# A change to a kernel

A Trainium2 kernel in raw Bass. Each change is traced through the code before it is run; then its result is given, and at the end why.

## The inputs

From the reference program:

~~~python
D_MODEL = 1024
BATCH = 1
SEQ = 128
DEPTH = 2
DEC_BATCH = 1
DEC_SEQ = 1024
PAST_LEN = 128
GRID_W = 64
N_EVEN = (DEPTH + 1) // 2
N_ODD = DEPTH // 2
ATT_WIDTH = D_MODEL // 2
POOL_WIDTH = D_MODEL - ATT_WIDTH
ATT_HEADS = 4
ATT_DH = ATT_WIDTH // (2 * ATT_HEADS)
ATT_DV = 2 * ATT_DH
Q_BLOCK = 128
ROPE_BASE = 10000.0
POOL_WINDOWS = (2, 4, 8, 16)
POOL_GROUP = POOL_WIDTH // len(POOL_WINDOWS)
GLA_HEADS = 4
GLA_DK_TOTAL = D_MODEL // 2
GLA_DV_TOTAL = D_MODEL
GLA_DK = GLA_DK_TOTAL // GLA_HEADS
GLA_DV = GLA_DV_TOTAL // GLA_HEADS
GATE_RANK = 16
GATE_TEMP = 16.0
CHUNK = 64
ODD_IN = 2 * GLA_DK_TOTAL + 2 * GLA_DV_TOTAL + 2 * GATE_RANK
FFN_HIDDEN = ((8 * D_MODEL + 3 * 256 - 1) // (3 * 256)) * 256
EPS = 1e-6
kernel_name = "hybrid_diffattn_pool_gla_prefix_dit_step"
F32 = jnp.float32
_drawn_inputs = setup_inputs
def setup_inputs(seed: int = 0) -> dict:
    key = jax.random.key(seed)
    ks = jax.random.split(key, 32)
    def nrm(k, shape, scale):
        return jax.random.normal(k, shape, F32) * scale
    D = D_MODEL
    return {
        "x_prompt": nrm(ks[0], (BATCH, SEQ, D), 1.0),
        "x_sample": nrm(ks[1], (DEC_BATCH, DEC_SEQ, D), 1.0),
        "c": nrm(ks[2], (DEC_BATCH, D), 1.0),
        "cache_attn_k": nrm(ks[3], (DEC_BATCH, N_EVEN, PAST_LEN, ATT_HEADS, 2, ATT_DH), 1.0),
        "cache_attn_v": nrm(ks[4], (DEC_BATCH, N_EVEN, PAST_LEN, ATT_HEADS, ATT_DV), 1.0),
        "state_gla": nrm(ks[5], (DEC_BATCH, N_ODD, 2, GLA_HEADS, GLA_DK, GLA_DV), 0.5),
        "c_ctx": nrm(ks[6], (D,), 1.0),
        "norm1_g": 1.0 + nrm(ks[7], (DEPTH, D), 0.05),
        "norm2_g": 1.0 + nrm(ks[8], (DEPTH, D), 0.05),
        "w_mod": nrm(ks[9], (DEPTH, D, 6 * D), 0.5 * D ** -0.5),
        "b_mod": nrm(ks[10], (DEPTH, 6 * D), 0.02),
        "w_in_even": nrm(ks[11], (N_EVEN, D, 3 * ATT_WIDTH + POOL_WIDTH), D ** -0.5),
        "lam_params": nrm(ks[12], (N_EVEN, 4, ATT_DH), 0.1),
        "subln_g": 1.0 + nrm(ks[13], (N_EVEN, ATT_WIDTH), 0.05),
        "w_pool": nrm(ks[14], (N_EVEN, len(POOL_WINDOWS), POOL_GROUP, POOL_GROUP), POOL_GROUP ** -0.5),
        "pool_scale": 1.0 + nrm(ks[15], (N_EVEN, POOL_WIDTH), 0.1),
        "w_out_even": nrm(ks[16], (N_EVEN, D, D), D ** -0.5),
        "w_in_odd": nrm(ks[17], (N_ODD, D, ODD_IN), D ** -0.5),
        "w_gate_up": nrm(ks[18], (N_ODD, 2, GATE_RANK, GLA_DK_TOTAL), GATE_RANK ** -0.5),
        "b_gate": nrm(ks[19], (N_ODD, 2, GLA_DK_TOTAL), 0.1),
        "gla_norm_g": 1.0 + nrm(ks[20], (N_ODD, GLA_DV_TOTAL), 0.05),
        "w_out_odd": nrm(ks[21], (N_ODD, GLA_DV_TOTAL, D), GLA_DV_TOTAL ** -0.5),
        "w_ffn_in": nrm(ks[22], (DEPTH, D, 2 * FFN_HIDDEN), D ** -0.5),
        "w_ffn_out": nrm(ks[23], (DEPTH, FFN_HIDDEN, D), FFN_HIDDEN ** -0.5),
        "final_g": 1.0 + nrm(ks[24], (D,), 0.05),
    }
def setup_inputs(seed=0):
    import zlib
    import numpy as np
    out = dict(_drawn_inputs(seed))
    spreads = {}
    factors = {'cache_attn_k': 5.096,
     'cache_attn_v': 4.338,
     'state_gla': 8.0,
     'lam_params': 3.79,
     'subln_g': 3.496,
     'pool_scale': 2.696,
     'gla_norm_g': 5.919,
     'norm2_g': 2.883}
    for name, (base, spread) in spreads.items():
        noise = np.random.default_rng([zlib.crc32(name.encode()), seed]).standard_normal(out[name].shape)
        drawn = base * np.exp(spread * noise) if base else spread * noise
        out[name] = jnp.asarray(drawn.astype(out[name].dtype))
    for name, factor in factors.items():
        out[name] = (out[name] * factor).astype(out[name].dtype)
    return out
~~~

## The kernel

This version passes the check below. Parts that the changes do not touch are left out, as marked.

~~~python
from contextlib import ExitStack
import concourse.bass as bass
from concourse import mybir
F32 = mybir.dt.float32
F32R = mybir.dt.float32r
U32 = mybir.dt.uint32
ALU = mybir.AluOpType
ACT = mybir.ActivationFunctionType
AX_X = mybir.AxisListType.X
P = 128
D = 1024
KT = D // P
# ... lines 13 to 15 left out
NC = 3
CW = T // NC
# ... lines 18 to 31 left out
PADW = PAD + CTX + 2 * PAD + LAT + PAD
# ... lines 33 to 43 left out
def build(nc, inp, out):
    base = (nc.sbuf_base + 63) // 64 * 64
    def at(name, shape, dtype, offset):
        return nc.alloc_sbuf_tensor_at(name, shape, dtype, offset=base + offset)
    XB = 4 * KT * T
    C0 = 6656
    HH0, HL0, X0, W0 = C0, C0 + XB, C0 + 2 * XB, C0 + 3 * XB
# ... lines 51 to 62 left out
    ones = const("ones", [P, P])
# ... lines 64 to 114 left out
    def scale_columns(dve, n):
        kind = (SCALE1, SCALE2)[n % 2]
        dve.scalar_tensor_tensor(out=amod[:, n], in0=mod[:, n // 2, kind * KT:(kind + 1) * KT, :], scalar=1.0,
                                 in1=gnorm[:, n].unsqueeze(2).broadcast_to([P, KT, 2]), op0=ALU.add, op1=ALU.mult)
    mod_flat = mod[:].rearrange("p l m v -> p (l m) v")
    bmod_flat = bmod[:].rearrange("p l m -> p (l m)")
    class ModulationBeside:
        def __init__(self, sem, k, ps, offset, small, m0, tiles, scales=(), junk=None):
            self.m0, self.tiles, self.scales = m0, tiles, scales
            self.wmt = [at(f"wmt{k}_{j}", [P, D], F32, offset + j * 4 * D) for j in range(2)]
            self.silu_row = at(f"silu_row{k}", [P, 2, D], F32, offset + 8 * D)
            self.acc = at(f"macc{k}", [P, 4, 2], F32, small)
            assert tiles % 4 == 0 and max(small + 32, offset + 16 * D) <= END
            self.row_in, self.row_silu = sem("row_in"), sem("row_silu")
            self.wmt_in, self.wmt_used = [sem(f"wmt_in{j}") for j in range(2)], sem("wmt_used")
            self.mod_taken = sem("mod_taken")
            if ps is None:
                self.unused = at(f"munused{k}", [P, D], F32, junk)[:]
            else:
                self.unused = ps[:, 6:8].rearrange("p b n -> p (b n)")
# ... lines 135 to 143 left out
        def multiply(self, dve, n):
# ... lines 145 to 154 left out
            if n % 4 == 3:
                group = slice(self.m0 + n - 3, self.m0 + n + 1)
                dve.wait_ge(self.wmt_used, 2 * n + 2)
                dve.tensor_tensor(mod_flat[:, group], self.acc[:], bmod_flat[:, group].unsqueeze(2).broadcast_to([P, 4, 2]),
                                  ALU.add).then_inc(self.mod_taken, 1)
        def finish(self, dve):
            if self.scales:
                dve.wait_ge(self.mod_taken, self.tiles // 4)
            for n in self.scales:
                scale_columns(dve, n)
    def product(pe, acc, w_hi, w_lo, in_hi, in_lo, first, last, resumed=False):
        pe.matmul(acc, w_hi, in_hi, start=first, stop=False, skip_group_check=resumed)
# ... lines 167 to 178 stand in the diff
            added = 0
            self.place, self.adds = {}, {}
            for e, (ft, c) in enumerate(order):
                if c in self.adds:
                    added += 1
                self.adds[c] = added
                self.place[ft, c] = (e, None if self.first(ft, c) else added - 1)
        def first(self, ft, c):
# ... lines 187 to 195 stand in the diff
            if a is None or (ft, c) in self.order[len(self.order) - self.direct:]:
                return
# ... lines 198 to 204 stand in the diff
            mm = pe.matmul(bank, ones[:], self.stat[:, c], start=True, stop=not direct)
# ... lines 206 to 212 stand in the diff
            self.power(act, c)
        def logarithm(self, act, c, bank):
            act.wait_ge(self.averaged, c + 1)
            act.activation(self.stat[:, c], bank, ACT.Ln, bias=eps[:], scale=1.0 / D).then_inc(self.logged, 1)
        def power(self, act, c):
            act.wait_ge(self.logged, c + 1)
            act.activation(self.stat[:, c], self.stat[:, c], ACT.Exp, scale=-0.5).then_inc(self.rooted, 1)
        def scale(self, dve, c, kk):
            if kk == 0:
                dve.wait_ge(self.rooted, c + 1)
            for cols, v in pieces[c]:
                loc = slice(cols.start - c * CW, cols.stop - c * CW)
                last = dve.scalar_tensor_tensor(out=hl_f32[:, kk, cols], in0=x[:, kk, cols], scalar=amod[:, self.n, kk, v:v + 1],
                                                in1=self.stat[:, c, loc], op0=ALU.mult, op1=ALU.mult)
            last.then_inc(self.scaled, 1)
        def high_part(self, act, c, kk):
            act.wait_ge(self.scaled, KT * c + kk + 1)
            for cols, v in pieces[c]:
                last = act.activation(hh[:, kk, cols], hl_f32[:, kk, cols], ACT.Identity,
                                      bias=mod[:, self.layer, self.shift * KT + kk, v:v + 1])
            last.then_inc(self.high, 1)
        def low_part(self, dve, c, kk):
            dve.wait_ge(self.high, KT * c + kk + 1)
            for cols, v in pieces[c]:
                last = dve.scalar_tensor_tensor(out=hl[:, kk, cols], in0=hl_f32[:, kk, cols],
                                                scalar=mod[:, self.layer, self.shift * KT + kk, v:v + 1],
                                                in1=hh[:, kk, cols].bitcast(F32), op0=ALU.add, op1=ALU.subtract)
            last.then_inc(self.low, 1)
        def scale_final(self, dve, c, kk):
            if kk == 0:
                dve.wait_ge(self.rooted, c + 1)
            dve.scalar_tensor_tensor(out=hl_f32[:, kk, cs[c]], in0=x[:, kk, cs[c]], scalar=gnorm[:, self.n, kk:kk + 1],
                                     in1=self.stat[:, c], op0=ALU.mult, op1=ALU.mult).then_inc(self.scaled, 1)
# ... lines 246 to 253 left out
    class FirstGlaHead:
        def __init__(self):
            TB = 4 * T
            self.q_t = at("first_q_t", [P, 2, T], F32, W0 + 16 * TB)
            self.qk = at("first_qk", [P, 2, T], F32, W0 + 18 * TB)
            self.k_t = at("first_k_t", [P, 2, T], F32, W0 + 2 * TB)
            self.decay = at("first_decay", [P, 2, NCHUNK], F32, W0 + 20 * TB + 16 * P)
# ... lines 261 to 265 left out
        def load(self, sp):
            for dst, j, done in ((self.q_t, 6, self.sums_in), (self.qk, 0, self.qk_in)):
                sp.dma_start(dst[:], gla_dram[j:j + 2].rearrange("m p t -> p m t")).then_inc(done, 16)
# ... lines 269 to 290 left out
    class OddProjection:
# ... lines 292 to 298 left out
        def __init__(self, sem, k, ps, w_dram, ffn):
            self.ps, self.w_dram, self.ffn, self.norm = ps, w_dram, ffn, None
            WB = 4 * D
            o = W0
            self.raw = [at(f"oraw{k}_{j}", [P, D], F32, o + j * WB) for j in range(2)]
            self.ex_raw = at(f"exraw{k}", [P, KT * DH], F32, o + 2 * WB)
            self.ex_hi = at(f"exhi{k}", [P, KT, DH], F32R, o + 2 * WB + 4 * KT * DH)
            self.ex_lo = at(f"exlo{k}", [P, KT, DH], F32R, o + 2 * WB + 8 * KT * DH)
            self.whi = at(f"owhi{k}", [P, self.NB, KT, P], F32R, W0 + 6 * WB)
            self.wlo = at(f"owlo{k}", [P, self.NB, KT, P], F32R, W0 + 10 * WB)
            o = W0 + 14 * WB
            self.turn = at(f"turn{k}", [P, 2, T], F32, o)
            self.turn_flat = self.turn[:].rearrange("p j t -> p (j t)")
            self.gd = at(f"gd{k}", [DH, T], F32, o + 8 * T)
            self.up = at(f"up{k}", [48, HEADS, P], F32, o + 12 * T)
            assert 12 * T + 4 * HEADS * P <= 4 * WB
            o = W0 + 18 * WB
            self.mods = ModulationBeside(lambda name: sem("odd_" + name), f"{k}_odd", None, o, o + 20 * D, 8 * KT, 24, (3,), junk=o + 16 * D)
            self.z = at(f"z{k}", [P, 2, T], F32, X0)
            self.soft = at(f"soft{k}", [P, 2, T], F32, X0 + 8 * T)
            self.decay_sum = at(f"decay_sum{k}", [P, 2, T], F32, X0 + 16 * T)
            self.scan_mask = at(f"scan_mask{k}", [P, T], F32, X0 + 24 * T)
            self.w_in = [sem(f"ow_in{j}") for j in range(2)]
            self.w_high, self.w_low, self.used_part = sem("ow_high"), sem("ow_low"), sem("used_part")
            self.copied, self.silu_out = sem("copied"), sem("silu_out")
            self.tile_out, self.sums_out = [sem(f"tile_out{j}") for j in range(2)], sem("sums_out")
            self.extra_in, self.extra_high_done, self.extra_low_done = sem("extra_in"), sem("extra_high"), sem("extra_low")
            self.extra_mm, self.extra_out = sem("extra_mm"), sem("extra_out")
            self.up_in, self.mask_in, self.spilled = sem("up_in"), sem("mask_in"), sem("spilled")
            self.z_done, self.z_out = sem("z_done"), sem("z_out")
            self.soft_step, self.gate_sum, self.scanned = sem("soft_step"), sem("gate_sum"), sem("scanned")
            self.head = first_gla_head
            self.head.begin(sem)
# ... lines 332 to 344 left out
        def sync(self, sp):
# ... lines 346 to 377 left out
            for c in range(NC):
                sp.wait_ge(self.ffn["added"], self.ffn["before_last"] + KT * (c + 1))
# ... lines 380 to 424 left out
        def scalar(self, act):
# ... lines 426 to 435 left out
            def softplus(h):
# ... lines 437 to 442 left out
                act.activation(self.soft[:], self.soft[:], ACT.Ln, bias=ones[:, 0:1]).then_inc(self.soft_step, 1)
# ... lines 444 to 480 left out
        def tensor(self, pe, mean_bank):
# ... lines 482 to 491 left out
            def first_pair():
                pe.wait_ge(self.extra_low_done, 1)
                pe.wait_ge(self.ffn["added"], self.ffn["before_last"] + NC * KT)
# ... lines 495 to 551 left out
        def vector(self, dve):
            def gate_sums(h):
# ... lines 554 to 560 left out
                dve.tensor_tensor_scan(self.decay_sum[:, 0], self.scan_mask[:], self.z[:, 0], 0.0, ALU.mult,
                                       ALU.add).then_inc(self.scanned, 1)
                dve.tensor_tensor_scan(self.decay_sum[:, 1, ::-1], self.scan_mask[:], self.z[:, 1, ::-1], 0.0, ALU.mult,
                                       ALU.add).then_inc(self.scanned, 1)
# ... lines 565 to 609 left out
    class OutWeights:
        place = (0, 1, 2, 1, 2, 0, 1, 2)
        tile_ahead = {3: 1, 4: 2, 5: 0, 6: 3, 7: 4}
        def __init__(self, name, w_dram, raw_off, first_off, over_raw_in=False):
            self.over_raw_in = over_raw_in
            def sem(what):
                semaphores.append(nc.alloc_semaphore(f"{name}_{what}"))
                return semaphores[-1]
            WB = 4 * D
            self.w_dram = w_dram
            self.raw = [at(f"{name}_raw{j}", [P, D], F32, raw_off + j * WB) for j in range(2)]
            off = [first_off, W0 + 18 * WB, W0 + 20 * WB]
            self.whi = [at(f"{name}_whi{j}", [P, KT, P], F32R, off[j]) for j in range(3)]
            self.wlo = [at(f"{name}_wlo{j}", [P, KT, P], F32R, off[j] + WB) for j in range(3)]
            self.w_in, self.w_high, self.w_low = [sem(f"w_in{j}") for j in range(2)], sem("w_high"), sem("w_low")
# ... lines 625 to 639 left out
    class LastHead:
# ... lines 641 to 644 left out
        def __init__(self, o_tok, esum, ss, rinv, oscale, half):
            self.o_tok, self.esum, self.ss, self.rinv, self.oscale, self.half = o_tok, esum, ss, rinv, oscale, half
            self.blocks = (range(0, 4), range(4, 8), range(8, 9))
# ... lines 648 to 651 left out
        def bank(self, b):
# ... lines 653 to 655 left out
        def scales(self, pool):
# ... lines 657 to 661 left out
            pool.tensor_scalar(self.oscale, self.oscale, 1.0 / P, EPS, ALU.mult, ALU.add).then_inc(self.scale_step, 1)
# ... lines 663 to 671 left out
        def turn(self, pe, b):
# ... lines 673 to 676 left out
            for j, t in enumerate(self.blocks[b]):
                mm = pe.transpose(self.bank(b)[:, j * P:(j + 1) * P], self.o_tok[:, t], ident[:])
            mm.then_inc(self.turned, 1)
        def high(self, act, b):
            act.wait_ge(self.turned, b + 1)
            act.activation(o_hi[HEADS - 1][:, self.cols(b)], self.bank(b), ACT.Copy,
                           scale=subg[:, HEADS - 1:HEADS]).then_inc(self.o_high, 1)
        def low(self, dve, b):
            dve.wait_ge(self.o_high, b + 1)
            dve.scalar_tensor_tensor(out=o_lo[HEADS - 1][:, self.cols(b)], in0=self.bank(b), scalar=subg[:, HEADS - 1:HEADS],
# ... lines 687 to 698 left out
    class LastGlaHead:
# ... lines 700 to 704 left out
        def __init__(self, o_tok, ss, rstd, half):
            self.o_tok, self.ss, self.rstd, self.half = o_tok, ss, rstd, half
            self.blocks = (range(0, 4), range(4, 8), range(8, 9))
# ... lines 708 to 714 left out
        def scales(self, pool):
            pool.tensor_scalar(self.rstd, self.ss, DK_SCALE * DK_SCALE / (2 * P), EPS, ALU.mult, ALU.add).then_inc(self.rooted, 1)
# ... lines 717 to 720 left out
        def turn(self, pe, b):
            j, blocks, cols, bank = self.part(b)
# ... lines 723 to 726 left out
            for i, t in enumerate(blocks):
                mm = pe.transpose(bank[:, i * P:(i + 1) * P], self.o_tok[:, t, j * P:(j + 1) * P], ident[:])
            mm.then_inc(self.turned, 1)
        def finish(self, dve, b):
            j, blocks, cols, bank = self.part(b)
            tile = self.first + j
            dve.wait_ge(self.turned, b + 1)
            dve.scalar_tensor_tensor(out=hl_f32[:, tile, cols], in0=bank, scalar=vnorm[:, tile:tile + 1],
                                     in1=hh_f32[:, tile, cols], op0=ALU.mult, op1=ALU.mult).then_inc(self.finished, 1)
        def high(self, act, b):
            j, blocks, cols, bank = self.part(b)
            act.wait_ge(self.finished, b + 1)
            act.activation(hh[:, self.first + j, cols], hl_f32[:, self.first + j, cols], ACT.Copy).then_inc(self.o_high, 1)
        def low(self, dve, b):
            j, blocks, cols, bank = self.part(b)
# ... lines 742 to 756 left out
    def trunk(layer, weights, residual, in_hi, in_lo, first_mod, MODS, scales=(), odd=None, result=None, pending=None):
        s, sem, ps, k = stage()
        N = FFN_PAIRS
        LAST = KT - 2
        with s:
            WB = 4 * D
            raw_in = at(f"raw_in{k}", [P, 2, 2 * D], F32, W0)
            wi_hi = at(f"wi_hi{k}", [P, 2, 2, KT, P], F32R, W0 + 6 * WB)
            wi_lo = at(f"wi_lo{k}", [P, 2, 2, KT, P], F32R, W0 + 10 * WB)
            wo_hi = at(f"wo_hi{k}", [P, 2, 2, KT // 2, P], F32R, W0 + 14 * WB)
            wo_lo = at(f"wo_lo{k}", [P, 2, 2, KT // 2, P], F32R, W0 + 16 * WB)
            wo_raw = at(f"wo_raw{k}", [P, 2, 2, KT // 2, P], F32, W0 + 16 * WB)
            s_hi = at(f"s_hi{k}", [P, 4, KT // 2, P], F32R, W0 + 2 * WB)
            s_lo = at(f"s_lo{k}", [P, 4, KT // 2, P], F32R, W0 + 4 * WB)
            s_raw = at(f"s_raw{k}", [P, 4, KT // 2, P], F32, W0 + 4 * WB)
            o = W0 + 18 * WB
            hid = at(f"hid{k}", [P, 2, NC, CW], F32, o)
            homes = ([o + 8 * T + 4 * CW * j for j in range(8)] + [W0 + 8 * WB + 4 * CW * j for j in range(5)]
                     + [W0 + 12 * WB + 4 * CW * j for j in range(5)])
# ... lines 776 to 780 left out
            order = [(m, c) for m in range(LAST) for c in range(NC)] + [(m, c) for c in range(NC) for m in (LAST, LAST + 1)]
            norm = Seam(sem, k, "mid", W0 + 4 * WB, order, 2 * layer + 1, layer, SHIFT2)
            mods = ModulationBeside(sem, k, None, W0 + 14 * WB, o + 4 * WB, first_mod, MODS, scales, junk=W0 + (10 if weights.over_raw_in else 2) * WB)
            MOD_AHEAD = pending.mods_ahead if pending is not None else 0
            place = {v: e for e, v in enumerate(order)}
# ... lines 786 to 789 left out
            if pending is not None:
                pending.begin(lambda name: sem("pending_" + name), ps)
            late = pending.late if pending is not None else ()
# ... lines 793 to 814 left out
            wsum, tsum = sem("wsum"), sem("tsum")
            made, silu_done, hid_done, fac_high, fac_low = sem("made"), sem("silu_done"), sem("hid_done"), sem("fac_high"), sem("fac_low")
            out_acc, added = sem("out_acc"), sem("added")
            f_in, f_out = inp["w_ffn_in"][layer], inp["w_ffn_out"][layer]
            L = N - 1
            BL = N_ITEMS * L
            closing = [(ft, c) for c in range(NC) for ft in range(KT)]
            end_bank = [ps[:, b, 0:CW] for b in (4, 0, 5)]
            x_final = lambda c, ft: BL + KT * c + ft + 1
            y_out = sem("y_out")
            if odd is not None:
                odd = OddProjection(sem, k, ps, odd, dict(win_low=win_low, made=made, out_acc=out_acc, added=added, before_last=BL))
# ... lines 827 to 833 stand in the diff
                def stream(g):
                    sp.dma_start(x[:, 2 * g:2 * g + 2], residual[:, 2 * g:2 * g + 2]).then_inc(x_in[g], 16)
                def load_in(i, t):
                    if weights.over_raw_in and isinstance(i, int):
                        if t == 0:
                            sp.wait_ge(weights.w_low, KT)
                        else:
                            sp.wait_ge(multiplied, NC * LAST)
                    sp.dma_start(raw_in[:, t], f_in[t]).then_inc(first_in[t], 16)
                def load_unit(i, t, ab):
                    wait(sp, win_low, i, 4, 2 * t + ab - 1)
# ... lines 845 to 855 left out
                if pending is None:
# ... lines 857 to 886 left out
                if odd is not None:
                    odd.sync(sp)
                    return
                for c in range(NC):
                    for g in range(KT // 2):
                        sp.wait_ge(tail.scaled, KT * c + 2 * g + 2)
# ... lines 893 to 895 left out
            def _(act):
# ... lines 897 to 923 left out
                def silu(i, n, t, c, bank):
                    wait(act, made, i, 12, bank[0] + 1)
                    if n == 0:
                        wait(act, fac_low, i, 9, 0)
                    act.activation(hid[:, t, c], ps[:, bank[0] % 4, 0:CW], ACT.Silu).then_inc(silu_done, 1)
# ... lines 929 to 947 left out
                def square_final(c, ft):
                    act.wait_ge(added, x_final(c, ft))
                    tail.square(act, ft, c)
# ... lines 951 to 969 left out
                if pending is None:
# ... lines 971 to 973 left out
                if pending is not None:
# ... lines 975 to 977 left out
                if pending is not None:
# ... lines 979 to 991 left out
                norm.root(act, 0, mean_bank[0])
# ... lines 993 to 998 left out
                norm.root(act, 1, mean_bank[1])
# ... lines 1000 to 1002 left out
                norm.root(act, 2, mean_bank[2])
# ... lines 1004 to 1028 left out
                if odd is not None:
                    odd.extra_high(act)
# ... lines 1031 to 1033 left out
                tail.root(act, 0, end_bank[0])
                silu(L, 5, 1, 2, (10,))
                if odd is not None:
                    for kk in range(4):
                        tail.high_part(act, 0, kk)
                    tail.high_part(act, 0, 4)
                    plain_high(5)
                    tail.high_part(act, 0, 5)
                    square_final(1, 0)
                    square_final(1, 1)
                    tail.high_part(act, 0, 6)
                    square_final(1, 2)
                    tail.high_part(act, 0, 7)
                    for ft in range(3, KT):
                        square_final(1, ft)
                    odd.cast(act, 0)
                    odd.cast(act, 1)
                    for ft in range(4):
                        square_final(2, ft)
                    tail.root(act, 1, end_bank[1])
                    for ft in range(4, KT):
                        square_final(2, ft)
                    for kk in range(KT):
                        tail.high_part(act, 1, kk)
                        if kk == 4:
                            tail.root(act, 2, end_bank[2])
                    for kk in range(KT):
                        tail.high_part(act, 2, kk)
                    odd.scalar(act)
                    return
# ... lines 1064 to 1075 stand in the diff
                def split_in(t):
                    pool.wait_ge(win_high, 2 * t + 2)
                    pool.tensor_tensor(wi_lo[:, t].rearrange("p a k n -> p (a k n)"), raw_in[:, t],
                                       wi_hi[:, t].rearrange("p a k n -> p (a k n)").bitcast(F32), ALU.subtract).then_inc(win_low, 2)
                def split_unit(i, t, ab):
                    wait(pool, win_high, i, 4, 2 * t + ab + 1)
                    pool.tensor_tensor(wi_lo[:, 0, ab].rearrange("p k n -> p (k n)"), raw_in[:, 0, ab * D:(ab + 1) * D],
                                       wi_hi[:, 0, ab].rearrange("p k n -> p (k n)").bitcast(F32), ALU.subtract).then_inc(win_low, 1)
                def split_out(i):
                    wait(pool, wout_high, i, 2, 1)
                    wait(pool, wsum, i, 4, 4)
                    pool.tensor_tensor(wo_lo[:].rearrange("p t h k n -> p (t h k n)"), wo_raw[:].rearrange("p t h k n -> p (t h k n)"),
# ... lines 1088 to 1101 left out
                if pending is not None:
# ... lines 1103 to 1129 left out
                if odd is not None:
                    odd.extra_low(pool)
                for c in range(2):
                    for ft in range(KT):
                        tail.total(pool, ft, c)
                if odd is not None:
                    odd.split(pool, 0)
                for ft in range(KT):
                    tail.total(pool, ft, 2)
                if odd is not None:
                    odd.split(pool, 1)
                if odd is not None:
                    odd.gpsimd(pool)
            @block.tensor
            def _(pe):
                def tile(m, c, kks=range(KT)):
# ... lines 1146 to 1148 left out
                    for kk in kks:
                        mm = product(pe, bank_at(m, c), weights.hi(m)[:, kk], weights.lo(m)[:, kk], in_hi(kk, cs[c]), in_lo(kk, cs[c]),
                                     kk == 0, kk == kks[-1] and kks is not early)
                    if kks is not early:
# ... lines 1153 to 1160 left out
                def item(i, e):
                    what, m, bank, ft, c = items[e]
                    acc = ps[:, bank, 0:CW]
# ... lines 1164 to 1166 left out
                    wait(pe, added, i, N_ITEMS, before_in_bank(e))
# ... lines 1168 to 1181 left out
                def hidden(i, n, beside=(), order=blocks):
                    t, ab, c = order[n]
# ... lines 1184 to 1191 left out
                    elif n == 11 and order is last_blocks:
# ... lines 1193 to 1205 left out
                def contract(c, fts=range(KT)):
                    pe.wait_ge(fac_low, 9 * L + (4, 5, 6)[c])
                    pe.wait_ge(wout_low, 2 * L + 1)
                    for ft in fts:
                        pe.wait_ge(added, BL + (max(0, KT * c + ft - 3)))
                        for t in range(2):
                            f = plain_fac[t, c]
                            mm = product(pe, ps[:, 4 + ft % 4, 0:CW], wo_hi[:, t, ft // 4, ft % 4], wo_lo[:, t, ft // 4, ft % 4],
                                         fac_hi[f][:], fac_lo[f][:], t == 0, t == 1)
                        mm.then_inc(out_acc, 1)
# ... lines 1216 to 1223 left out
                if pending is not None:
# ... lines 1225 to 1234 left out
                for m in range(2 if pending is not None else 0, LAST):
# ... lines 1236 to 1264 left out
                body(1)
                with pe.Fori(2, L) as i:
                    body(i)
                for n, beside in enumerate(portions(CLOSING)):
                    hidden(L, n, beside)
                for n in range(6, 9):
                    hidden(L, n, order=last_blocks)
                contract(0)
                hidden(L, 9, order=last_blocks)
                tail.mean(pe, 0, end_bank[0])
                for n in (10, 11):
# ... lines 1276 to 1285 stand in the diff
                    tail.mean(pe, 2, end_bank[2])
            @block.vector
            def _(dve):
                def evict(m, c):
                    dve.wait_ge(multiplied, place[m, c] + 1)
                    dve.wait_ge(x_in[m // 2], 16)
                    for cols, v in pieces[c]:
                        loc = slice(cols.start - c * CW, cols.stop - c * CW)
                        last = dve.scalar_tensor_tensor(out=x[:, m, cols], in0=bank_at(m, c)[:, loc],
                                                        scalar=mod[:, layer, GATE1 * KT + m, v:v + 1], in1=x[:, m, cols],
                                                        op0=ALU.mult, op1=ALU.add)
                    last.then_inc(taken, 1)
                def gate(i, n, t, c, block):
                    wait(dve, silu_done, i, 6, n + 1)
                    wait(dve, made, i, 12, block + 1)
                    dve.tensor_tensor(hid[:, t, c], ps[:, block % 4, 0:CW], hid[:, t, c], ALU.mult).then_inc(hid_done, 1)
                def add_into(ft, c, bank):
                    for cols, v in pieces[c]:
                        loc = slice(cols.start - c * CW, cols.stop - c * CW)
                        last = dve.scalar_tensor_tensor(
                            out=x[:, ft, cols], in0=ps[:, bank, loc],
                            scalar=mod[:, layer, GATE2 * KT + ft, v:v + 1], in1=x[:, ft, cols],
                            op0=ALU.mult, op1=ALU.add)
                    last.then_inc(added, 1)
                def add(i, e):
                    what, m, bank, ft, c = items[e]
                    wait(dve, out_acc, i, N_ITEMS, e + 1)
                    if before_in_x(e) is not None:
                        wait(dve, added, i, N_ITEMS, before_in_x(e))
                    add_into(ft, c, bank)
                def plain_add(c, fts=range(KT)):
                    for ft in fts:
                        dve.wait_ge(out_acc, BL + KT * c + ft + 1)
                        add_into(ft, c, 4 + ft % 4)
                def weight_sums(i):
# ... lines 1321 to 1323 left out
                    dve.tensor_tensor(s[0], a21, a22, ALU.add).then_inc(wsum, 1)
# ... lines 1325 to 1350 left out
                def late_factors(i):
                    hidden_sum(i, 4, hid[:, 1, 2], hid[:, 0, 2], ALU.subtract)
                    hidden_sum(i, 2, fac_raw[4][:], hid[:, 0, 1], ALU.add)
# ... lines 1354 to 1356 left out
                def portions(i, counts):
                    a = 0
                    for n, count in enumerate(counts):
                        for e in range(a, a + count):
                            add(i - 1, e)
# ... lines 1362 to 1374 left out
                if pending is not None:
# ... lines 1376 to 1412 left out
                plain_add(0)
                gate(L, 4, 1, 1, 9)
                plain_low(4)
                if odd is not None:
                    tail.through(dve, 0, 0, 4)
                    gate(L, 5, 1, 2, 11)
                    tail.through(dve, 0, 4, 7)
                    plain_low(5)
                    tail.through(dve, 0, 7, 8)
                    plain_add(1, range(0, 3))
                    tail.through(dve, 0, 8, 9)
                    plain_add(1, range(3, 6))
                    tail.through(dve, 0, 9, KT + 2)
                    plain_add(1, range(6, KT))
                    plain_add(2)
                    odd.vector(dve)
                    return
                for kk in range(4):
                    tail.scale_final(dve, 0, kk)
                gate(L, 5, 1, 2, 11)
                plain_low(5)
                plain_add(1, range(0, 4))
# ... lines 1435 to 1443 stand in the diff
        KALL = T + CTX
        UN = NT
        UNITS = HEADS * UN
        KB = NT
        with s:
            set0 = P0_OFF
            o = w_off
            cv = at(f"cv{k}", [P, HEADS, P], F32, o)
            wp = at(f"wp{k}", [P, HEADS, P], F32, o + 2048)
            o += 4096
            turned_q = at(f"turned_q{k}", [P, LAT], F32, o)
# ... lines 1455 to 1525 left out
            def _(sp):
                def turn_heads(src, dst, done):
                    for b in range(8):
                        to, of = slice(16 * b, 16 * b + 16), slice(16 * (b ^ 1), 16 * (b ^ 1) + 16)
                        sp.dma_start(dst[to, :], src[of, lat]).then_inc(done, 16)
# ... lines 1531 to 1533 left out
                for dst, src in ((cos, inp["c_cos"]), (sin, inp["c_sin"])):
                    sp.dma_start(dst[:], src).then_inc(trig_in, 16)
# ... lines 1536 to 1547 left out
            def _(dve):
# ... lines 1549 to 1559 left out
                def rope_sum(h, n):
                    src, t = (q_of, k_of)[n](h), (turned_q, turned_k)[n]
                    dve.wait_ge(rope_part, 4 * (h - 1) + 2 * n + 2)
                    dve.tensor_tensor(src[:, lat], src[:, lat], t[:], ALU.add).then_inc(roped, 1)
                def combine(n):
# ... lines 1565 to 1572 left out
                    dve.scalar_tensor_tensor(out=prob[0][r][:, 0:w], in0=prob[1][r][:, 0:w], scalar=w1[:, r:r + 1],
                                             in1=prob[0][r][:, 0:w], op0=ALU.mult, op1=ALU.add).then_inc(combined, 1)
# ... lines 1575 to 1611 left out
            def _(act):
# ... lines 1613 to 1642 left out
                def exps(n):
# ... lines 1644 to 1646 left out
                    for a in range(2):
                        act.wait_ge(maxed, 2 * n + a + 1)
                        dst, src = prob[a][r], ps[:, 3 * a:3 * a + 3, 0:CW]
                        if u == 0:
                            act.activation(dst[:, 0:CTX], ps[:, 3 * a, 0:CTX], ACT.Exp, bias=nmax[:, r, a:a + 1],
                                           accum_out=esum[:, h % 2, a, u:u + 1]).then_inc(exped, 1)
                        else:
                            act.activation(dst[:].rearrange("p (b n) -> p b n", b=NC), src, ACT.Exp, bias=nmax[:, r, a:a + 1],
# ... lines 1655 to 1710 left out
            def _(pool):
# ... lines 1712 to 1720 left out
                def scales(h):
# ... lines 1722 to 1728 left out
                    pool.tensor_scalar(oscale[:, r], oscale[:, r], 1.0 / P, EPS, ALU.mult, ALU.add).then_inc(final_step, 1)
# ... lines 1730 to 1846 left out
    def opening(w_dram, result, w_off):
        s, sem, ps, k = stage()
# ... lines 1849 to 1851 left out
        with s:
# ... lines 1853 to 1863 left out
            stat = at(f"stat{k}", [P, T], F32, o)
            even = at(f"even{k}", [P, T], F32, o + 4 * T)
            odd = [stat, at(f"odd{k}", [P, T], F32, o + 8 * T)]
# ... lines 1867 to 1880 left out
            squared, summed, averaged, logged, rooted = (sem("squared"), sem("summed"), sem("averaged"), sem("logged"),
# ... lines 1882 to 1900 left out
            def _(sp):
# ... lines 1902 to 1925 left out
                for p in range(PAIRS):
# ... lines 1927 to 1933 left out
                    if p == 2:
                        sp.wait_ge(rows_done, GROUPS)
                        for dst, src in ((cos, inp["c_cos"]), (sin, inp["c_sin"])):
                            sp.dma_start(dst[:], src).then_inc(trig_in, 16)
# ... lines 1938 to 1946 left out
            def _(act):
# ... lines 1948 to 1965 left out
                for g in range(GROUPS):
                    act.wait_ge(x_in[g], 16)
                    if g:
                        act.wait_ge(summed, g)
                    act.activation(even[:], x[:, 2 * g], ACT.Square).then_inc(squared, 1)
                act.wait_ge(cleared, 3)
                act.activation(silu_c[:, 0, 0:1], ones[:, 0:1], ACT.Ln)
                act.wait_ge(averaged, GROUPS)
                act.activation(stat[:].rearrange("p (b n) -> p b n", b=NC), ps[:, 0:NC, 0:CW], ACT.Ln, bias=eps[:],
                               scale=1.0 / D).then_inc(logged, 1)
                act.wait_ge(logged, 1)
                act.activation(stat[:], stat[:], ACT.Exp, scale=-0.5).then_inc(rooted, 1)
# ... lines 1978 to 1993 left out
            def _(pool):
                pool.memset(silu_pad[:], 0.0).then_inc(cleared, 1)
                pool.memset(ones[:], 1.0).then_inc(cleared, 1)
# ... lines 1997 to 2014 left out
                def double(g, b):
                    src, dst, n = win[0 if b == 0 else 1 + (b - 1) % 2], win[1 + b % 2], PADW + 1 - (2 << b)
                    then(pool.tensor_tensor(dst[:, 0:n], src[:, 0:n], src[:, 1 << b:n + (1 << b)], ALU.add))
# ... lines 2018 to 2041 left out
            def _(pe):
# ... lines 2043 to 2074 left out
                for g in range(GROUPS):
                    pe.wait_ge(summed, g + 1)
                    for c in range(NC):
                        mm = pe.matmul(ps[:, c, 0:CW], ones[:], odd[g % 2][:, cs[c]], start=g == 0, stop=g == GROUPS - 1)
# ... lines 2079 to 2102 left out
            def _(dve):
                def total(g):
# ... lines 2105 to 2107 left out
                    dve.tensor_tensor(odd[g % 2][:], x[:, 2 * g + 1], x[:, 2 * g + 1], ALU.mult).then_inc(own_squared, 1)
                    dve.wait_ge(squared, g + 1)
                    dve.wait_ge(own_squared, g + 1)
                    dve.tensor_tensor(odd[g % 2][:], odd[g % 2][:], even[:], ALU.add).then_inc(summed, 1)
                def modulation_of(g):
                    dve.wait_ge(mod_done, g + 1)
                    tiles = slice(2 * g, 2 * g + 2)
                    dve.tensor_tensor(kinds(mod[:, 0, 0:2 * KT])[:, :, tiles],
                                      ps[:, 7, 8 * g:8 * g + 8].rearrange("p (a m v) -> p a m v", a=2, v=2),
                                      bmod[:, 0, 0:2 * KT].rearrange("p (a m) -> p a m", a=2)[:, :, tiles].unsqueeze(3).broadcast_to([P, 2, 2, 2]),
                                      ALU.add).then_inc(modulated, 1)
                    dve.wait_ge(modulated, 2 * g + 1)
                    dve.scalar_tensor_tensor(out=amod[:, 0, tiles], in0=mod[:, 0, SCALE1 * KT + 2 * g:SCALE1 * KT + 2 * g + 2], scalar=1.0,
                                             in1=gnorm[:, 0, tiles].unsqueeze(2).broadcast_to([P, 2, 2]), op0=ALU.add,
# ... lines 2122 to 2135 left out
                def scale(kk):
                    for cols, v in ((slice(0, CTX), 0), (slice(CTX, T), 1)):
                        last = dve.scalar_tensor_tensor(out=hl_f32[:, kk, cols], in0=x[:, kk, cols], scalar=amod[:, 0, kk, v:v + 1],
                                                        in1=stat[:, cols], op0=ALU.mult, op1=ALU.mult)
                    last.then_inc(scaled, 1)
                def low_part(kk):
                    dve.wait_ge(high, kk + 1)
                    for cols, v in ((slice(0, CTX), 0), (slice(CTX, T), 1)):
                        last = dve.scalar_tensor_tensor(out=hl[:, kk, cols], in0=hl_f32[:, kk, cols],
                                                        scalar=mod[:, 0, SHIFT1 * KT + kk, v:v + 1], in1=hh[:, kk, cols].bitcast(F32),
                                                        op0=ALU.add, op1=ALU.subtract)
                    last.then_inc(low, 1)
                def rope(n):
# ... lines 2149 to 2161 left out
                    dve.tensor_tensor(src[:, lat], src[:, lat], turned[:], ALU.add).then_inc(roped, 1)
# ... lines 2163 to 2165 left out
                dve.tensor_reduce(sgn[:], rot_t[:], AX_X, ALU.add, negate=True)
                dve.tensor_reduce(pick[:], ident[:].rearrange("p (q n) -> p n q", n=32)[:, 0:2], AX_X, ALU.add).then_inc(picked, 1)
# ... lines 2168 to 2189 left out
                dve.tensor_reduce(lamw[:, 0:2], lamp[:, 0:3:2], AX_X, ALU.add).then_inc(lam_step, 1)
                dve.tensor_scalar(subg[:], subg[:], 1.0 - LAM_INIT, None, ALU.mult)
                for p in range(PAIRS):
# ... lines 2193 to 2196 left out
                    if p == 0:
# ... lines 2198 to 2200 left out
                        dve.tensor_scalar(neglam[:], lamw[:, 4:5], -LAM_INIT, None, ALU.add)
                mods.finish(dve)
    def gla(weights, first_head):
        s, sem, ps, k = stage()
        TB = 4 * T
        OC = 2 * P
        NPAIR = NCHUNK // 2
        KVS = 2 * NPAIR
        with s:
# ... lines 2210 to 2246 left out
            for n in range(KVS):
# ... lines 2248 to 2255 left out
                for src, m, dst in todo:
                    group.append((d, src, m, dst, latest[d]))
                    count += 1
                    latest[d] = count
                    made.setdefault((d, dst), count)
# ... lines 2261 to 2338 left out
            def _(act):
# ... lines 2340 to 2364 left out
                def out_of_psum(h, t):
                    n = NT * h + o_place[t]
                    src, dst = ps[:, 6 + n % 2, 0:OC], o_tok[h % 2][:, t]
# ... lines 2368 to 2371 left out
                    act.activation(dst, src, ACT.Square, accum_out=ss[h % 2][:, t:t + 1]).then_inc(squared, 1)
                    act.wait_ge(squared, n + 1)
                    act.activation(dst, src, ACT.Copy).then_inc(o_out, 1)
# ... lines 2375 to 2402 left out
            def _(pool):
# ... lines 2404 to 2413 left out
                def root(h):
                    n = 4 * h
                    pool.wait_ge(squared, NT * (h + 1))
                    need(pool, normed, NT * h)
                    pool.tensor_scalar(rstd[:], ss[h % 2][:], DK_SCALE * DK_SCALE / OC, EPS, ALU.mult, ALU.add).then_inc(rooted, 1)
                    pool.wait_ge(rooted, n + 1)
                    pool.tensor_tensor(rstd[:], rstd[:], half[:], ALU.pow).then_inc(rooted, 1)
                    pool.wait_ge(rooted, n + 2)
                    pool.tensor_scalar(rstd[:], rstd[:], DK_SCALE, None, ALU.mult).then_inc(rooted, 2)
# ... lines 2423 to 2429 left out
                for h in range(HEADS):
                    if h + 1 < HEADS:
                        keys(h + 1, 0)
                    if h >= 1:
                        root(h - 1)
# ... lines 2435 to 2443 left out
            def _(dve):
# ... lines 2445 to 2448 left out
                def scores_out(h, r):
# ... lines 2450 to 2452 left out
                    dst = a_t[h % 2][:, blocks.start:blocks.stop]
                    dve.wait_ge(a_done, ROUNDS * h + r + 1)
                    if d == 0:
                        if r == 0:
                            need(dve, o_done, NT * (h - 1))
                        dve.tensor_tensor(dst, src, twice.broadcast_to([P, w, P]), ALU.mult).then_inc(a_out, 1)
                    else:
                        dve.wait_ge(a_out, ROUNDS * h + r - len(BLOCKS) + 1)
                        dve.copy_predicated(dst, strict.bitcast(U32).broadcast_to([P, w, P]), src).then_inc(a_out, 1)
                def step(h, n):
                    dve.wait_ge(kv_done, KVS * h + n + 1)
                    for d, src, chunk, dst, before in updates[n]:
                        kv = ps[:, KV_BANKS[n % 2][chunk % 2], 0:OC]
                        if dst == d:
                            need(dve, states_out, 32 * h)
                        elif h >= 1:
                            dve.wait_ge(o_done, NT * (h - 1) + o_place[dst // 2] + 1)
                        if src is None:
                            dve.tensor_scalar(state[d][:, dst], kv, 1.0, None, ALU.mult).then_inc(stepped, 1)
                        else:
# ... lines 2473 to 2476 left out
                            dve.scalar_tensor_tensor(out=state[d][:, dst], in0=state[d][:, src],
                                                     scalar=decay[h % 2][:, d, chunk:chunk + 1], in1=kv,
                                                     op0=ALU.mult, op1=ALU.add).then_inc(stepped, 1)
# ... lines 2480 to 2490 left out
                dve.tensor_tensor(mask_gla[:, 0], mask_gla[:, 0], a_t[1][:, 0], ALU.add).then_inc(masked, 1)
# ... lines 2492 to 2508 left out
            def _(pe):
# ... lines 2510 to 2540 left out
                def outputs(h, t):
# ... lines 2542 to 2549 left out
                    bank = 6 + n % 2
                    pe.matmul(ps[:, bank, 0:OC], a_t[h % 2][:, t], v_tok[h % 2][:, t], start=True, stop=False, skip_group_check=True)
                    for d, c in inter[t]:
                        rows = slice(c % 2 * GCH, (c % 2 + 1) * GCH)
                        mm = pe.matmul(ps[rows, bank, 0:OC], q_t[h % 2][:, d, c * GCH:(c + 1) * GCH], state[d][:, c],
# ... lines 2555 to 2588 left out
    even_out = OutWeights("even_out", inp["w_out_even"], W0 + 40 * D, W0 + 48 * D)
    first_gla_head = FirstGlaHead()
    last_head = attention(qkvu, WQ, even_out)
    trunk(0, even_out, inp["x"], lambda kk, cols: (o_hi[kk] if kk < HEADS else p_hi[kk - HEADS])[:, cols],
          lambda kk, cols: (o_lo[kk] if kk < HEADS else p_lo[kk - HEADS])[:, cols], MOD_FIRST + 36, 12, (2,), odd=inp["w_in_odd"], pending=last_head)
    recycle()
    odd_out = OutWeights("odd_out", inp["w_out_odd"], W0, W0 + 8 * D, over_raw_in=True)
# ... lines 2596 to 2599 left out
def layout(a):
# ... lines 2601 to 2605 left out
        kk, n = w.shape
# ... lines 2607 to 2624 left out
    order = []
    for h in range(HEADS):
        order += [h, 4 + h, 8 + 2 * h, 9 + 2 * h, 16 + 2 * h, 17 + 2 * h]
    r["w_in_odd"] = tiles(w[:, :ODD_TILES * P])[order]
# ... lines 2629 to 2662 left out
    e = np.ones((P, len(WINDOWS), 2, PAD), np.float32)
# ... lines 2664 to 2668 left out
    scan = np.ones((P, T), np.float32)
# ... lines 2670 to 2691 left out
~~~

## The check

Each version is built for the chip and then run in the instruction-level simulator with its race detector on. The run must end, and the outputs must be finite and agree with the reference within bounds. A version can fail by a data race, a semaphore race, a deadlock, NaN or inf, wrong values, a read of memory that it has not written, or a refusal by the build. The simulator fills memory that was never written with NaN and refuses most reads of bytes that still belong to an earlier tile. The race detector takes semaphore waits and drains, with what follows from them, as order. Queue order serves between TensorE's matmuls and transposes, except in the row-tile case below; on another engine it does not order a compute instruction's write after an earlier compute instruction's read, whatever the distance. It also counts as data races, when nothing orders them, two engines on one PSUM bank and 32-partition quadrant, reads included; two matmuls from different row tiles of one tiling mode into one bank and quadrant; and two Pool instructions in which different Q7 cores both read or both write the same 16 partitions, the cores being counted from each operand's start partition. A wait on an engine's compute instruction covers its earlier compute instructions. Most reads of SBUF or PSUM bytes last written under another tensor's name are refused, padding included.

## Change 1, to the kernel above

~~~diff
--- before.py
+++ after.py
@@ -167,12 +167,12 @@
         pe.matmul(acc, w_hi, in_lo, start=False, stop=False, skip_group_check=resumed)
         return pe.matmul(acc, w_lo, in_hi, start=False, stop=last, skip_group_check=resumed)
     class Seam:
-        def __init__(self, sem, k, tag, offset, order, n, layer=None, shift=None, direct=0):
-            self.order, self.n, self.layer, self.shift, self.direct = order, n, layer, shift, direct
+        def __init__(self, sem, k, tag, offset, order, n, layer=None, shift=None, direct=0, ring=2, more=0):
+            self.order, self.n, self.layer, self.shift, self.direct, self.ring = order, n, layer, shift, direct, ring
             k = f"{k}_{tag}"
             sem = lambda name, sem=sem: sem(f"{tag}_{name}")
             self.stat = at(f"stat{k}", [P, NC, CW], F32, offset)
-            self.sq = [at(f"sq{k}_{j}", [P, CW], F32, offset + 4 * CW * (NC + j)) for j in range(2)]
+            self.sq = [at(f"sq{k}_{j}", [P, CW], F32, offset + 4 * CW * (NC + j) if j < 2 else more + 4 * CW * (j - 2)) for j in range(ring)]
             self.squared, self.summed, self.averaged = sem("squared"), sem("summed"), sem("averaged")
             self.logged, self.rooted = sem("logged"), sem("rooted")
             self.scaled, self.high, self.low = sem("scaled"), sem("high"), sem("low")
@@ -187,9 +187,9 @@
             return next(f for f, b in self.order if b == c) == ft
         def square(self, act, ft, c):
             e, a = self.place[ft, c]
-            if a is not None and a >= 2:
-                act.wait_ge(self.summed, a - 1)
-            dst = self.stat[:, c] if a is None else self.sq[a % 2][:]
+            if a is not None and a >= self.ring:
+                act.wait_ge(self.summed, a - self.ring + 1)
+            dst = self.stat[:, c] if a is None else self.sq[a % self.ring][:]
             act.activation(dst, x[:, ft, cs[c]], ACT.Square).then_inc(self.squared, 1)
         def total(self, pool, ft, c):
             e, a = self.place[ft, c]
@@ -198,7 +198,7 @@
             pool.wait_ge(self.squared, e + 1)
             if a:
                 pool.wait_ge(self.summed, a)
-            pool.tensor_tensor(self.stat[:, c], self.stat[:, c], self.sq[a % 2][:], ALU.add).then_inc(self.summed, 1)
+            pool.tensor_tensor(self.stat[:, c], self.stat[:, c], self.sq[a % self.ring][:], ALU.add).then_inc(self.summed, 1)
         def mean(self, pe, c, bank):
             direct = [v for v in self.order[len(self.order) - self.direct:] if v[1] == c]
             pe.wait_ge(self.summed, self.adds[c] - len(direct))
@@ -206,7 +206,7 @@
             for v in direct:
                 e, a = self.place[v]
                 pe.wait_ge(self.squared, e + 1)
-                mm = pe.matmul(bank, ones[:], self.sq[a % 2][:], start=False, stop=v == direct[-1])
+                mm = pe.matmul(bank, ones[:], self.sq[a % self.ring][:], start=False, stop=v == direct[-1])
             mm.then_inc(self.averaged, 1)
         def root(self, act, c, bank):
             self.logarithm(act, c, bank)
@@ -827,7 +827,7 @@
                 tail = Seam(sem, k, "end", W0 + 4 * WB, closing, 2, 1, SHIFT1)
                 odd.norm = tail
             else:
-                tail = Seam(sem, k, "end", W0 + 4 * WB, closing, 4, direct=2)
+                tail = Seam(sem, k, "end", W0 + 4 * WB, closing, 4, direct=4, ring=4, more=W0 + 2 * WB)
             block = s.enter_context(nc.Block())
             @block.sync
             def _(sp):
@@ -1064,12 +1064,11 @@
                 plain_high(5)
                 for ft in range(KT):
                     square_final(1, ft)
-                for ft in range(6):
+                for ft in range(3):
                     square_final(2, ft)
-                tail.logarithm(act, 1, end_bank[1])
-                for ft in range(6, KT):
+                tail.root(act, 1, end_bank[1])
+                for ft in range(3, KT):
                     square_final(2, ft)
-                tail.power(act, 1)
                 tail.root(act, 2, end_bank[2])
             @block.gpsimd
             def _(pool):
@@ -1276,10 +1275,11 @@
                     hidden(L, n, order=last_blocks)
                 pe.wait_ge(tail.logged, 1)
                 contract(1)
-                contract(2, range(0, 6))
+                first_fts = 6 if odd is not None else 3
+                contract(2, range(0, first_fts))
                 pe.wait_ge(silu_done, 6 * N)
                 tail.mean(pe, 1, end_bank[1])
-                contract(2, range(6, KT))
+                contract(2, range(first_fts, KT))
                 if odd is not None:
                     odd.tensor(pe, end_bank[2])
                 else:
@@ -1435,9 +1435,11 @@
                 for kk in range(4, KT):
                     tail.scale_final(dve, 0, kk)
                     plain_add(1, range(kk, kk + 1))
-                plain_add(2)
+                plain_add(2, range(0, 7))
+                tail.scale_final(dve, 1, 0)
+                plain_add(2, range(7, KT))
                 for c in (1, 2):
-                    for kk in range(KT):
+                    for kk in range(1 if c == 1 else 0, KT):
                         tail.scale_final(dve, c, kk)
     def attention(qkvu, w_off, weights):
         s, sem, ps, k = stage()
~~~

### Trace

1. The diff, hunk by hunk.
 - `Seam.__init__`: adds `ring=2, more=0`; `sq` has `ring` tiles, those from j=2 up at `more + 4*CW*(j-2)`.
 - `square`: the reuse wait becomes `summed >= a - ring + 1` when `a >= ring`, slot `a % ring`.
 - `total`: reads slot `a % ring`.
 - `mean`: its direct matmuls read slot `a % ring`.
 - Layer 1 tail: `direct=4, ring=4, more=W0 + 2*WB`.
 - Activation queue: squares (2,0..2), root 1, squares (2,3..7), root 2.
 - PE queue: without `odd`, `contract(2, range(0,3))`, mean 1 into bank 0, `contract(2, range(3,8))`, mean 2 into bank 5.
 - DVE queue: adds (2,0..6), `scale_final(1,0)`, add (2,7), then the other final scales.

2. Numbering of the tail. `closing` runs c outer, ft inner, 24 entries. For c=0, ft 0 has a=None and ft 1..7 have a=0..6. For c=1, ft 1..7 have a=7..13. For c=2, ft 1..7 have a=14..20. So `adds` is 7, 14, 21. The last four entries, (2,4)..(2,7), have a=17..20 and `total` returns for them, so `summed` ends at 17. `mean` for c=2 waits for 21-4=17, which is reachable.

3. Do the ring slots get overwritten early? First trips a=0..3 use slots 0..3 with no wait. a=4 waits for `summed >= 1`, which is the total of a=0, the slot's last user. Middle: a=10 waits for 7, the total of a=6. Last: a=17 (slot 1) waits for 14, a=18 (slot 2) for 15, a=19 (slot 3) for 16, a=20 (slot 0) for 17. The largest wait equals the largest value. The four direct squares occupy four different slots. This closes. For the two other `Seam` calls shown, ring=2 gives `a >= 2` and `a - 1`, as before.

4. Are the two new tiles placed over live bytes? CW=384, so each is 1536 bytes and both span W0+2WB to W0+2WB+3072, inside `s_hi` (W0+2WB..4WB). The first write there is a=2, the square of (0,3), which waits for `added >= BL+4`. That add waits for `out_acc` of `contract(0)`, a matmul issued after the `portions(CLOSING)` items that read `s_hi`; MATMULs complete in program order by the Trainium skill's TensorE page. Layer 1 has `over_raw_in`, so its `junk` lies at W0+10WB. `homes` begin at W0+8WB. `raw_in[:, 0]` ends at W0+2WB. The tiles are written by the square before any total or mean reads them, under their own names. The lines making `s_hi` are left out, but nothing printed conflicts.

5. Can the new order deadlock? Root 1 needs `averaged >= 2`. PE reaches mean 1 after `contract(2, range(0,3))`, whose waits on `added` are for BL+13, +14, +15, all met by `plain_add(1)`. Mean 1 needs `summed >= 14`, from the squares of c=1. Activation first does (2,0..2), needing BL+19, which DVE supplies before its new `scale_final(1,0)`. DVE's adds (2,3..6) need `contract(2, 3..6)`, whose highest wait is BL+19. Then `scale_final(1,0)` waits for `rooted >= 2`, which does not depend on add (2,7). `contract(2,7)` waits for BL+20, already supplied. No cycle.

6. Do the `scaled` counts still match? DVE issues c=0 kk 0..7, then (1,0), then c=1 from kk=1, then c=2. The ninth increment remains (1,0), so `KT*c + 2*g + 2` keeps its meaning. The loop starts at 1 only for c=1, so nothing is scaled twice.

7. Is bank 0 free at the earlier mean 1? `silu_done >= 6*N` stays in front. `contract(2,2)` waits for BL+15, and DVE places `gate(L,5,...)` ahead of `plain_add(1)`, so its earlier gate reads are covered.

8. Is bank 5 free at mean 2? `end_bank` is banks 4, 0, 5. `contract` writes `ps[:, 4 + ft % 4]`, so (2,1) and (2,5) use bank 5. The product of (2,5) is read by DVE in `add_into(5, 2, 5)`, which raises `added` to BL+22. PE may overwrite it only after that value. The last contract wait is ft=7: 16+7-3, so BL+20, which covers the add of (2,3) and no later.

9. Does the wait in `mean` supply the rest? It is `summed >= 17`. Pool's seventeenth total is a=16, entry (2,3), which waits for `squared >= 20`; that square waits for `added >= BL+20`. Again only add (2,3). The next PE instruction is `pe.matmul(bank, ones[:], self.stat[:, c], start=True, ...)` into bank 5. The waits on `squared` for (2,4) and onward stand after this matmul. With `direct=2`, the wait was 19, a=18, the square of (2,5), hence BL+22: exactly the release of bank 5. `direct=4` removes that implied order.

10. Could another path order them? The `else:` branch goes straight from `contract(2, range(3, KT))` to `tail.mean`. `out_acc` runs PE to DVE, the wrong way. `logged` is waited for only at 1. Mean 1's waits concern c=1. So the DVE read of bank 5 for (2,5) and the start matmul into the same bank, all quadrants, are unordered. The Trainium skill's PSUM page says such simultaneous access is a collision and that PSUM must be guarded by bank and quadrant. The first direct matmul, behind the square of (2,4) and so BL+21, is also too early.

11. Weighing: the ring, its placement, the counts and the waits hold. The uncovered pair is the DVE add of (2,5) against mean 2's first matmul. It lacks order on every schedule, so the race detector should report it; a lost product of (2,5) would be a value consequence behind that report. The forecast is a data race in PSUM bank 5.

Verdict before the run: it fails with a data race (chance of passing: 4 in 100).

### Result

The version failed with a data race.

~~~text
PsumBankConflict: PSUM bank conflict (core 0): PE WRITE(ps5) and the earlier DVE READ(ps5) both use PSUM bank 5, partitions 0-31, and nothing orders them: the earlier instruction is DVE instruction #2454 and engine PE is only synchronized with DVE instructions through #2452.
Prior Instruction I-19071 : DVE TensorScalarPtr wait:S[s5_out_acc]>=382 out=[dt.float32@x_74_set+6528:[[9216, 128], [1, 384]]] in=[dt.float32@ps5_set+2560:[[4096, 128], [1, 384]], dt.float32@mod_56_set+187:[[192, 128], [1, 1]], dt.float32@x_74_set+6528:[[9216, 128], [1, 384]]] op0=AluOpType.mult reverse0=False op1=AluOpType.add reverse1=False apply_transpose=False is_tensor_scalar_addr=False is_scalar_tensor_tensor=True is_tensor_tensor_scan=False negate_second_output=False  update:S[s5_added]++1
Current Instruction I-18156 :  PE Matmult wait:S[s5_end_summed]>=17 out=[dt.float32@ps5_set+2560:[[4096, 128], [1, 384]]] in=[dt.float32@stat5_end_14593_set+768:[[1152, 128], [1, 384]], dt.float32@ones_50_set:[[128, 128], [1, 128]]] start_tensor_calc=True stop_tensor_calc=False tile_size=(128, 128) tile_position=(0, 0) 
~~~

## Trying a fix

Steps 8 to 10 found it: DVE #2454 is the add of (2,5), `out_acc` >= 382 = BL+22 with BL = 360; `summed` >= 17 covers only #2452. `direct=4` set it off. PE needs `added` >= BL+22 before mean 2's start matmul, keeping the four direct squares.

~~~diff
--- before.py
+++ after.py
@@ -1284,4 +1284,5 @@
                     odd.tensor(pe, end_bank[2])
                 else:
+                    pe.wait_ge(added, x_final(2, 5))
                     tail.mean(pe, 2, end_bank[2])
             @block.vector
~~~

`x_final(2, 5)` is BL+22, raised by the very DVE instruction that last reads bank 5, so the start matmul follows it. No cycle arises: the matmuls of (2,5) to (2,7) are already issued, and DVE makes that add before `scale_final(1, 0)`. Bank 0 stays covered by `silu_done` and the contract waits, and `summed` still ends at 17. The remaining risk is a left-out user of the two new ring tiles' bytes. Chance of passing: 90 in 100.

The patched version passed the check.

The run confirms that the wait removes the reported race and that no second fault shows in the simulator; the patched version was not run on a chip. It cures the fault with no more order than needed, since the add of (2,5) is the last reader of bank 5. It gives up only a start of mean 2 ahead of that add; ring, order and `direct=4` stay.

## Why change 1 failed

A matmul's write must be ordered against every access of another engine to the same PSUM bank and quadrant, and a `start=True` matmul that overwrites a product must come after that product's last read. The rule comes from the check, and the Trainium skill's PSUM page agrees: guard by bank and quadrant. Before the change, the larger `summed` count implied that read.

The fault could show on a chip too: by that page two such accesses at the same time raise an error and can corrupt data, and a matmul that came first would overwrite the product. How often this would happen was not measured.

The trace in hindsight. The forecast was right, and by the real cause. Steps 8 and 9 decided it, and both hold; step 10 rightly ruled out the other paths.

The patched version settles for the simulator the doubts about ring reuse, the new tiles over `s_hi`, the reordered `scale_final(1,0)`, a deadlock and bank 0 at the earlier mean 1, since it keeps all of them. Step 4 rested partly on left-out lines that make `s_hi`. The early direct matmul after (2,4), noted in step 10, stands behind the repair's wait as well.

To carry over. When a change lets a reduction skip more of its trailing terms, recount which earlier instruction the smaller wait value still implies, and check that it covers the last reader of the PSUM bank the next `start=True` matmul overwrites.
